# A change to a kernel

A Trainium2 kernel in raw Bass. Each change is traced through the code before it is run; then its result is given, and at the end why.

## The inputs

From the reference program:

~~~python
D_MODEL = 1024
BATCH = 1
SEQ = 256
DEPTH = 1
ATT_HEADS = 8
HEAD_DIM = 64
ATT_WIDTH = ATT_HEADS * HEAD_DIM
MOBA_BLOCK = 256
MOBA_TOPK = 3
MOBA_QCHUNK = 32
REL_BUCKETS = 32
REL_MAX_DIST = 128
SSM_WIDTH = D_MODEL // 2
SSM_GROUP = 16
SSM_GROUPS = SSM_WIDTH // SSM_GROUP
SSM_STATE = 64
DT_MIN = 1e-3
DT_MAX = 1e-1
N_BRANCH = 2
IN_WIDTH = 3 * ATT_WIDTH + SSM_WIDTH + N_BRANCH * D_MODEL
N_EXPERTS = 32
TOP_K = 4
D_FF = D_MODEL
SWIGLU_ALPHA = 1.702
SWIGLU_LIMIT = 7.0
MOE_BLOCK = 256
RMS_EPS = 1e-6
N_MOD = 6
kernel_name = "hybrid_s5_moba_moe_adaln_block"
_drawn_inputs = setup_inputs
def setup_inputs(seed: int = 0) -> dict:
    key = jax.random.key(seed)
    ks = iter(jax.random.split(key, 32))
    f32 = jnp.float32
    L, D, G, P, C = DEPTH, D_MODEL, SSM_GROUPS, SSM_STATE, SSM_GROUP
    def nrm(shape, scale):
        return jax.random.normal(next(ks), shape, f32) * scale
    return {
        "x": nrm((BATCH, SEQ, D), 1.0),
        "c": nrm((BATCH, D), 1.0),
        "rel_bias": nrm((REL_BUCKETS, ATT_HEADS), 0.5),
        "w_ada": nrm((L, D, N_MOD * D), 0.5 * D ** -0.5),
        "b_ada": nrm((L, N_MOD * D), 0.02),
        "g_pre_mix": 1.0 + nrm((L, D), 0.05),
        "g_post_mix": 1.0 + nrm((L, D), 0.05),
        "g_pre_ffn": 1.0 + nrm((L, D), 0.05),
        "g_post_ffn": 1.0 + nrm((L, D), 0.05),
        "w_in": nrm((L, D, IN_WIDTH), D ** -0.5),
        "ssm_a_re": -0.5 + nrm((L, G, P), 0.01),
        "ssm_a_im": math.pi * jnp.arange(P, dtype=f32)[None, None, :] + nrm((L, G, P), 0.01),
        "ssm_log_dt": jax.random.uniform(next(ks), (L, G), f32,
                                         minval=math.log(DT_MIN), maxval=math.log(DT_MAX)),
        "ssm_b_re": nrm((L, G, P, C), (2 * C) ** -0.5),
        "ssm_b_im": nrm((L, G, P, C), (2 * C) ** -0.5),
        "ssm_c_re": nrm((L, G, C, P), (2 * P) ** -0.5 * 4.0),
        "ssm_c_im": nrm((L, G, C, P), (2 * P) ** -0.5 * 4.0),
        "ssm_d": nrm((L, SSM_WIDTH), 1.0),
        "w_glu": nrm((L, SSM_WIDTH, 2 * SSM_WIDTH), SSM_WIDTH ** -0.5),
        "w_ssm_out": nrm((L, SSM_WIDTH, D), SSM_WIDTH ** -0.5),
        "w_att_out": nrm((L, ATT_WIDTH, D), ATT_WIDTH ** -0.5),
        "w_out": nrm((L, D, D), D ** -0.5),
        "w_router": nrm((L, D, N_EXPERTS), D ** -0.5),
        "b_router": nrm((L, N_EXPERTS), 0.01),
        "w_exp_in": nrm((L, N_EXPERTS, D, 2 * D_FF), D ** -0.5),
        "b_exp_in": nrm((L, N_EXPERTS, 2 * D_FF), 0.01),
        "w_exp_out": nrm((L, N_EXPERTS, D_FF, D), D_FF ** -0.5),
        "b_exp_out": nrm((L, N_EXPERTS, D), 0.01),
    }
def setup_inputs(seed=0):
    import zlib
    import numpy as np
    out = dict(_drawn_inputs(seed))
    spreads = {}
    factors = {'g_post_ffn': 4.236,
     'ssm_a_re': 6.972,
     'b_router': 4.014,
     'b_exp_in': 8.0,
     'b_exp_out': 8.0}
    for name, (base, spread) in spreads.items():
        noise = np.random.default_rng([zlib.crc32(name.encode()), seed]).standard_normal(out[name].shape)
        drawn = base * np.exp(spread * noise) if base else spread * noise
        out[name] = __import__('jax').numpy.asarray(drawn.astype(out[name].dtype))
    for name, factor in factors.items():
        out[name] = (out[name] * factor).astype(out[name].dtype)
    return out
~~~

## The kernel

This version passes the check below. Parts that the changes do not touch are left out, as marked.

~~~python
from contextlib import ExitStack
import math
import numpy as np
import concourse.bass as bass
from concourse import mybir
F32 = mybir.dt.float32
F32R = mybir.dt.float32r
I32 = mybir.dt.int32
U32 = mybir.dt.uint32
ALU = mybir.AluOpType
ACT = mybir.ActivationFunctionType
AX = mybir.AxisListType.X
P = 128
D = 1024
T = 256
TT = T // P
KD = D // P
HEADS, HD = 8, 64
# ... lines 19 to 21 left out
GROUPS, GC, GP = 32, 16, 64
ST = GROUPS * GP // P
# ... lines 24 to 33 left out
C_ID, C_ONE, C_TRI, C_IOTA = 0, P, 2 * P, 3 * P
C_EVEN = 4 * P
# ... lines 36 to 43 left out
C_HOT = C_DIAG + NE
N_HOT = 2 * T - 1
C_QUART = C_HOT + N_HOT
C_N = C_QUART + 2 * P
# ... lines 48 to 54 stand in the diff
GATHERS = ["F", "QQHH", "HHH", "QBQ", "HHH", "QBQ", "HHH", "QBQ", "HHH", "QBQ", "HQQ"]
KIND = "".join(GATHERS)
FIRST_OF = [sum(map(len, GATHERS[:g])) for g in range(len(GATHERS) + 1)]
GROUP_OF = [g for g, kinds in enumerate(GATHERS) for _ in kinds]
# ... lines 59 to 81 left out
CHUNK = [sum(2 if q in "FB" else 1 for q in KIND[:p]) for p in range(NE + 1)]
# ... lines 83 to 94 left out
    elif name not in ADA and name[:2] != "wo":
# ... lines 96 to 137 left out
    def do(self, ins):
        ins.then_inc(self.sem, 1)
        self.n += 1
    def settle(self):
        self.eng.wait_ge(self.sem, self.at + self.n)
def build(nc, x, c, rel_bias, w_ada, b_ada, g_pre_mix, g_post_mix, g_pre_ffn, g_post_ffn, w_in,
# ... lines 144 to 147 left out
    with ctx:
# ... lines 149 to 153 left out
        xs = sb("xs", [P, TT, D])
        hT = sb("hT", [P, KD, T])
# ... lines 156 to 162 left out
        with ExitStack() as mixer:
            ring = mixer.enter_context(nc.sbuf_tensor("ring", [P, MIX_SLOTS + 2, PW], F32))
# ... lines 165 to 179 left out
        psum = ctx.enter_context(nc.psum_tensor("psum", [P, 8, 512], F32))
        bank = [psum[:, i, :] for i in range(8)]
        bu_re, bu_im = psum[:, 0:2, 0:T], psum[:, 0:2, T:2 * T]
# ... lines 183 to 187 left out
        ident = cst[:, C_ID:C_ID + P]
# ... lines 189 to 195 left out
        gs_t = xs[:, :, :].rearrange("p a n -> p (a n)").rearrange("p (j t) -> p j t", j=KD)
        gs_flat = xs[:, :, :].rearrange("p a n -> p (a n)")
        vv = carve(1024).rearrange("p (a n) -> p a n", a=TT)
        att_flat = carve(1024)
        attT = att_flat.rearrange("p (j t) -> p j t", j=4)
        ta_flat = carve(2048)
        ga_t = ta_flat.rearrange("p (j t) -> p j t", j=KD)
        ao_flat = carve(2048)
        aoT = ao_flat.rearrange("p (j t) -> p j t", j=KD)
        ssm_flat = carve(3584)
        z_re = [ssm_flat[:, 0:512], ao_flat[:, 0:512]]
        z_im = [ssm_flat[:, 512:1024], ao_flat[:, 512:1024]]
        tp = ssm_flat[:, 1024:1536]
        xre = [ssm_flat[:, 1536 + 1024 * n:2048 + 1024 * n] for n in range(2)]
        xim = [ssm_flat[:, 2048 + 1024 * n:2560 + 1024 * n] for n in range(2)]
        attn_flat = carve(2304)
        bias_m = [attn_flat[:, 384 * n:384 * n + 384] for n in range(2)]
        lg_m = [attn_flat[:, 768 + 384 * n:1152 + 384 * n] for n in range(2)]
        pt_m = [attn_flat[:, 1536 + 384 * n:1920 + 384 * n] for n in range(2)]
        turn_tmp = ao_flat[:, 1024:1536]
        btct = carve(2048)
        BT = btct[:, 0:1024].rearrange("p (r j s) -> p r j s", r=2, j=4)
        CT = btct[:, 1024:2048].rearrange("p (r j s) -> p r j s", r=2, j=4)
        row_g2 = btct[:, 0:1024]
        cond_flat = carve(1024)
        cond_b = cond_flat[:, 0:256].rearrange("p (k m) -> p k m", k=KD)
        firsts = cond_flat[:, 256:256 + P]
        ada_acc = carve(1024).rearrange("p (b n) -> p b n", b=2)
        b_rows = carve(512)
        b_in = qk_flat[:, 0:512].rearrange("p (r s c) -> p r s c", r=2, s=ST)
        b_bar = qk_flat[:, 512:1536].rearrange("p (r s c) -> p r s c", r=2, s=ST)
        b_tmp = qk_flat[:, 1536:1792].rearrange("p (s c) -> p s c", s=ST)
        b_tmp2 = qk_flat[:, 1792:2048].rearrange("p (s c) -> p s c", s=ST)
        c_in = ssm_flat[:, 0:512].rearrange("p (r j s) -> p r j s", r=2, j=4)
        c_pad = ssm_flat[:, 512:1536].rearrange("p (r j s) -> p r j s", r=2, j=4)
        tab_c = ring[:, MIX_SLOTS, :].rearrange("p (s t) -> p s t", s=ST)
        tab_s = ring[:, MIX_SLOTS + 1, :].rearrange("p (s t) -> p s t", s=ST)
        tab_1 = ta_flat.rearrange("p (s t) -> p s t", s=ST)
        tab_2 = ao_flat.rearrange("p (s t) -> p s t", s=ST)
        vrow = attn_flat[0:64, 0:P]
        ldt_in = attn_flat[0:ST, 140:142]
        relb = attn_flat[0:BUCKETS + 1, 128:128 + HEADS]
        bline = attn_flat[0:HEADS, 256:256 + N_HOT]
        junk = ssm_flat[:, 2304:3328]
        hot = ssm_flat[0:BUCKETS + 1, 1600:1600 + N_HOT]
# ... lines 241 to 302 left out
        ada_part, ada_copied, ada_done, ada_emptied, scaled, b_rows_clear = (
            sem("ada_part"), sem("ada_copied"), sem("ada_done"), sem("ada_emptied"), sem("scaled"), sem("b_rows_clear"))
        angle_ready = sem("angle_ready")
        trig_ready, tables_shared, tables_begun, tables_ready, z_ready = (
            sem("trig_ready"), sem("tables_shared"), sem("tables_begun"), sem("tables_ready"), sem("z_ready"))
        bias_out, bias_in = sem("bias_out"), [sem("bias_in0"), sem("bias_in1")]
        moe_in = sem("moe_in")
        fill_done, dve_emptied, act_emptied = sem("fill_done"), sem("dve_emptied"), sem("act_emptied")
# ... lines 311 to 313 left out
        vrow_turned, vcol_ready, cond_ready = sem("vrow_turned"), sem("vcol_ready"), sem("cond_ready")
        dt_ready, theta_ready, sine_ready = sem("dt_ready"), sem("theta_ready"), sem("sine_ready")
        bc_padded, bc_turned, bc_ready = sem("bc_padded"), sem("bc_turned"), sem("bc_ready")
        bline_done, bline_ready = sem("bline_done"), sem("bline_ready")
        squares, rstd_ready, normed = sem("squares"), sem("rstd_ready"), sem("normed")
        h_turned, hT_ready, rT_ready = sem("h_turned"), sem("hT_ready"), sem("rT_ready")
        bu_done, bu_read, x_ready, y_done = sem("bu_done"), sem("bu_read"), sem("x_ready"), sem("y_done")
# ... lines 321 to 368 left out
        def by_tile(v):
            return v.rearrange("p (m t) -> p m t", m=2)
# ... lines 371 to 381 left out
        def double(eng, steps, n, tiles):
# ... lines 383 to 386 left out
            tc, tsn = tab_c[:, tiles, :], tab_s[:, tiles, :]
# ... lines 388 to 407 left out
        def slot(s, k):
            return ring[:, s, :].rearrange("p (k n) -> p k n", k=k)
        block = ctx.enter_context(nc.Block())
        @block.sync
        def _(sp):
# ... lines 413 to 433 left out
            for a in range(TT):
                sp.dma_start(xs[:, a, :], x[0, a * P:(a + 1) * P, :]).then_inc(x_in, 16)
            for n, name in enumerate(MIX):
# ... lines 437 to 442 left out
                if n >= MIX_SLOTS:
                    before = MIX[n - MIX_SLOTS]
                    if before in ADA:
                        sp.wait_ge(ada_part, ADA.index(before) + 1)
                    else:
                        sp.wait_ge(fill_done, used_up(n - MIX_SLOTS))
                src, k = source(name)
                sp.dma_start(slot(s, k), src.rearrange("(k p) n -> p k n", p=P)).then_inc(slot_in[s], 16)
# ... lines 451 to 455 left out
            sp.wait_ge(x_ready, 8)
# ... lines 457 to 459 left out
            for name, s in (("ao", 1), ("so", 2), ("wo0", 3), ("wo1", 0)):
                assert MIX.index(name) % MIX_SLOTS == s
                sp.wait_ge(fill_done, used_up(MIX.index(name)))
# ... lines 463 to 482 left out
            for a in range(TT):
                sp.wait_ge(out_ready, a + 1)
                sp.dma_start(out[0, a * P:(a + 1) * P, :], xs[:, a, :]).then_inc(stored, 16)
            sp.wait_ge(stored, 16 * TT)
        @block.gpsimd
        def _(pool):
            G = Steps(pool, g_step)
            gtt = pool.tensor_tensor
            def gchain(ins):
                G.do(ins)
                G.settle()
# ... lines 494 to 497 left out
            def root(n, bias):
                gchain(pool.tensor_scalar(ms[:, n:n + 1], ss[:, n:n + 1], 1.0 / D, bias, ALU.mult, ALU.add))
                gtt(rstd[:, n:n + 1], ms[:, n:n + 1], nhalf[:, 0:1], ALU.pow).then_inc(rstd_ready, 1)
# ... lines 501 to 504 left out
            G.do(pool.memset(tab_s[:, :, 0:1], 0.0))
            pool.wait_ge(trig_ready, 1)
            G.do(pool.tensor_copy(e_re, ec))
            gchain(pool.tensor_copy(e_im, es))
            for n in range(5):
                level(pool, G, 1 << n)
# ... lines 511 to 514 left out
            def bias_matrix(h):
                if h >= 2:
                    pool.wait_ge(logits_ready, h - 1)
                else:
                    pool.wait_ge(vcol_ready, 1)
                for a, (lo, hi) in enumerate(((0, P), (P, 3 * P))):
                    src = bass.AP(tensor=bias_rows.tensor, offset=h * P * 512 + T - 1 - a * P,
                                  ap=[[511, P], [1, hi - lo]])
                    pool.dma_start(bias_m[h % 2][:, lo:hi], src).then_inc(bias_in[h % 2], 16)
            bias_matrix(0)
            bias_matrix(1)
            pool.wait_ge(angle_ready, 1)
# ... lines 527 to 549 stand in the diff
                for r in range(2):
                    pool.dma_start(b1_raw[(2 * h + r) * NE:(2 * h + r + 1) * NE, :].rearrange("e (g n) -> e g n", g=2),
                                   b_exp_in[0].rearrange("e (g n) -> e g n", g=2)[:, :, 512 * h:512 * h + 512]
                                   ).then_inc(moe_in, 16)
# ... lines 554 to 560 left out
            for a in range(TT):
                pool.dma_start(xs[:, a, :], x[0, a * P:(a + 1) * P, :]).then_inc(x_again, 16)
            for n in range(TT):
                pool.wait_ge(squares, TT + n + 1)
                gchain(gtt(ss[:, n:n + 1], ss_y[:, 2 * n:2 * n + 1], ss_y[:, 2 * n + 1:2 * n + 2], ALU.add))
# ... lines 566 to 569 left out
            for h in range(2):
                low = slice((2 * h + 1) * NE, (2 * h + 2) * NE)
                gtt(b1_hl[low, :], b1_raw[low, :], b1_hl[low, :].bitcast(F32), ALU.subtract).then_inc(b1_ready, 1)
# ... lines 573 to 577 left out
        def _(pe):
            def arrive(name):
                n = MIX.index(name)
                pe.wait_ge(slot_in[n % MIX_SLOTS], 16 * (n // MIX_SLOTS + 1))
                return n % MIX_SLOTS
            def free_bank(f):
                if f >= 2:
                    who, count = emptied(f - 2)
                    pe.wait_ge(emptied_sem[who], count)
                return bank[4 + f % 2]
# ... lines 588 to 590 left out
            pe.transpose(bank[3][:, 0:60], vrow[0:60, :], ident[0:60, 0:60]).then_inc(vrow_turned, 1)
            pe.wait_ge(relb_ready, 16)
            pe.wait_ge(hot_in, 16)
            pe.matmul(bank[6][0:HEADS, 0:N_HOT], relb, hot,
                      start=True, stop=True).then_inc(bline_done, 1)
            def ada_parts(n):
                before = [m for m in range(n) if ADA_BANK[m] == ADA_BANK[n]]
                if before:
                    pe.wait_ge(ada_emptied, before[-1] + 1)
                if n == 0:
                    pe.wait_ge(cond_ready, 1)
                    pe.wait_ge(b_rows_in, 16)
                w = slot(arrive(ADA[n]), 8)
                o = bank[ADA_BANK[n]]
                r = ADA_ROW[ADA[n]]
                for k in range(KD):
# ... lines 607 to 614 stand in the diff
            def features(name, b, k_n, rhs, between=None):
                s = MIX.index(name) % MIX_SLOTS
                f = FILL[(name, b)]
                out_b = free_bank(f)
                w = slot(s, k_n)
                for m in range(2):
                    col = (2 * b + m) * P
                    for k in range(k_n):
                        mm = pe.matmul(out_b[:, m * T:(m + 1) * T], w[:, k, col:col + P], rhs[:, k, :],
# ... lines 624 to 626 left out
                mm.then_inc(fill_done, 1)
            def tokens(name, a, lhs):
                s = MIX.index(name) % MIX_SLOTS
                f = FILL[(name, a)]
                out_b = free_bank(f)
                w = slot(s, 8)
                for k in range(KD):
# ... lines 634 to 673 stand in the diff
                    pe.wait_ge(act_emptied, emptied(FILL[("u", 1)])[1])
                    pe.wait_ge(ada_emptied, 8)
                else:
                    pe.wait_ge(bu_read, n)
                for r in range(2):
                    for m in range(2):
                        st = 2 * n + m
                        j, q = st // 4, st % 4
                        mm = pe.matmul(bank[m][:, r * T:(r + 1) * T], BT[32 * q:32 * q + 32, r, j, :],
                                       uT[32 * q:32 * q + 32, j, :], start=True, stop=True,
                                       tile_position=(32 * q, 0))
                mm.then_inc(bu_done, 1)
            def states_to_outputs(n):
                pe.wait_ge(x_ready, n + 1)
                if n == 0:
                    pe.wait_ge(ada_emptied, 9)
                j = n // 2
                if n % 2 == 0 and j >= 1:
                    pe.wait_ge(y_read, j)
                for m in range(2):
                    st = 2 * n + m
                    q = st % 4
                    o = bank[2][32 * q:32 * q + 32, 0:T]
                    pe.matmul(o, CT[:, 0, j, 32 * q:32 * q + 32], xre[n % 2][:, m * T:(m + 1) * T],
                              start=True, stop=False, tile_position=(0, 32 * q))
                    mm = pe.matmul(o, CT[:, 1, j, 32 * q:32 * q + 32], xim[n % 2][:, m * T:(m + 1) * T],
                                   start=False, stop=True, tile_position=(0, 32 * q))
                mm.then_inc(y_done, 1)
            for n, name in enumerate(("u", "q", "k", "v")):
                arrive(name)
# ... lines 704 to 710 stand in the diff
                    else:
                        ada_sum(4 + n)
            def scores(h):
                if h >= 2:
# ... lines 715 to 718 left out
                o = bank[6 + h % 2]
                for a in range(TT):
                    mm = pe.matmul(o[:, a * P:a * P + (a + 1) * P], qT[r:r + 64, h // 2, a * P:(a + 1) * P],
                                   kT[r:r + 64, h // 2, 0:(a + 1) * P], start=True, stop=True,
# ... lines 723 to 728 stand in the diff
            scores(1)
            ada_sum(9)
            def values(h):
                pe.wait_ge(pT_ready, h + 1)
                if h % 2 == 0 and h >= 2:
                    pe.wait_ge(att_ready, h // 2)
                if h == 0:
                    pe.wait_ge(ada_emptied, 10)
                r = 64 * (h % 2)
                o = bank[3][r:r + 64, 0:T]
                pe.matmul(o, vv[:, 0, h * HD:(h + 1) * HD], pt_m[h % 2][:, 0:T], start=True, stop=False,
                          tile_position=(0, r))
                pe.matmul(o[:, P:T], vv[:, 1, h * HD:(h + 1) * HD], pt_m[h % 2][:, T:3 * P],
                          start=False, stop=True, tile_position=(0, r)).then_inc(pv_done, 1)
            for h in range(HEADS):
                inputs_to_states(h)
                if 0 < h < HEADS - 1:
                    scores(h + 1)
                name = ("ga0", "ga1", "gs0", "gs1")[h // 2]
                if h % 2 == 0:
                    arrive(name)
                features(name, h % 2, 8, hT, (lambda h=h: values(h - 1)) if h else None)
                if h:
                    states_to_outputs(h - 1)
                pe.wait_ge(probs_ready, h + 1)
                for b in range(3):
                    mm = pe.transpose(bank[6 + h % 2][:, b * P:(b + 1) * P], lg_m[h % 2][:, b * P:(b + 1) * P], ident)
                mm.then_inc(p_turned, 1)
# ... lines 757 to 768 stand in the diff
            for b in range(4):
                features("glu", b, 4, uT)
            ada_sum(11)
            pe.wait_ge(glu_ready, 1)
            arrive("so")
# ... lines 774 to 776 left out
            arrive("wo0")
            arrive("wo1")
# ... lines 779 to 781 left out
            def turn_h2(a):
                pe.wait_ge(normed, TT + a + 1)
                for n in range(2):
                    if a:
                        pe.wait_ge(rT_ready, n + 1)
                    for k in range(4):
                        mm = pe.transpose(bank[6 + n][:, k * P:(k + 1) * P],
                                          h2[:, a, (4 * n + k) * P:(4 * n + k + 1) * P], ident)
# ... lines 790 to 795 left out
            pe.wait_ge(ada_emptied, len(ADA))
# ... lines 797 to 852 left out
            def up(p, h):
# ... lines 854 to 861 left out
                for k in range(8):
                    w, free = arrived(p, "in", k)
                    for b in range(2):
# ... lines 865 to 867 left out
                        elif KIND[p] == "H":
                            for n in range(2):
                                mm = pe.matmul(bank[b][64 * n:64 * n + 64, :], rows[:, k, :],
                                               w[:, FF * b + 512 * n:FF * b + 512 * n + 512], start=k == 0, stop=False,
                                               tile_position=(0, 64 * n), skip_group_check=True)
                        else:
                            for n in range(4):
                                mm = pe.matmul(bank[0][32 * n:32 * n + 32, 256 * b:256 * b + 256], rows[:, k, :],
                                               w[:, FF * b + 256 * n:FF * b + 256 * n + 256], start=k == 0 and b == 0, stop=False,
                                               tile_position=(0, 32 * n), skip_group_check=True)
# ... lines 878 to 880 left out
                for b in range(2):
                    if KIND[p] == "Q":
                        for i in range(2):
                            mm = pe.matmul(bank[0][:, 256 * b:256 * b + 256], sel[:, p % 2, i * P:(i + 1) * P],
                                           b1_hl[:, 512 * b + 256 * i:512 * b + 256 * i + 256], start=False, stop=i == 1,
                                           skip_group_check=True)
                    else:
                        half = slice(64 * h, 64 * h + 64) if is_big(p) else slice(0, P)
# ... lines 889 to 891 left out
            def up_first():
# ... lines 893 to 895 left out
                for k in range(8):
                    w, free = arrived(0, "in", k)
                    for b in range(2):
                        for n in range(2):
                            pe.matmul(bank[b][64 * n:64 * n + 64, :], xe[:, 0, k, 0:64],
                                      w[:, FF * b + 512 * n:FF * b + 512 * n + 512], start=k == 0, stop=False,
                                      tile_position=(0, 64 * n), skip_group_check=True)
                    for b in range(2):
                        for n in range(4):
                            mm = pe.matmul(bank[2][32 * n:32 * n + 32, 256 * b:256 * b + 256], xe[:, 0, k, 64:96],
                                           w[:, FF * b + 256 * n:FF * b + 256 * n + 256], start=k == 0 and b == 0, stop=False,
                                           tile_position=(0, 32 * n), skip_group_check=True)
                    mm.then_inc(free, 1)
                pe.wait_ge(sel_ready, 1)
                for b in range(2):
                    mm = pe.matmul(bank[b], sel[:, 0, 0:P], b1_hl[:, 512 * b:512 * b + 512], start=False, stop=True,
                                   skip_group_check=True)
                mm.then_inc(up_done, 1)
                for b in range(2):
                    for i in range(2):
                        mm = pe.matmul(bank[2][:, 256 * b:256 * b + 256], sel[:, 1, i * P:(i + 1) * P],
                                       b1_hl[:, 512 * b + 256 * i:512 * b + 256 * i + 256], start=False, stop=i == 1,
                                       skip_group_check=True)
                mm.then_inc(up_done, 1)
            def down_first(s):
                w, free = arrived(0, "out", s)
                for j in range(2):
                    first, last = s == 0 and j == 0, s == 3 and j == 1
# ... lines 924 to 944 left out
            def down(p, s):
# ... lines 946 to 954 left out
                for j in range(2):
                    first, last = s == 0 and j == 0, s == 3 and j == 1
                    if KIND[p] == "Q":
                        for n in range(4):
                            mm = pe.matmul(bank[2][32 * n:32 * n + 32, 0:256], aT[:, c % 4, j, 32 * s:32 * s + 32],
                                           w[:, D * j + 256 * n:D * j + 256 * n + 256], start=first, stop=last,
                                           tile_position=(0, 32 * n), skip_group_check=True)
# ... lines 962 to 981 left out
            def combine(p):
                pe.wait_ge(pickT_ready, PICKS[p + 1])
                pe.wait_ge(y_copied, p + 1)
                for h in range(2 if KIND[p] == "F" else 1):
                    c, kind = CHUNK[p] + h, like(p, h)
                    for a in range(TT):
                        turned = pickT_of(p, h)[:, a * P:(a + 1) * P]
                        for n in range(4):
# ... lines 990 to 996 left out
                            else:
                                mm = pe.matmul(acc(a, m), turned[rows], y, start=False, stop=p == NE - 1,
                                               tile_position=(rows.start, 0), skip_group_check=True)
# ... lines 1000 to 1041 left out
            with pe.If(more > 0):
                with pe.Fori(0, PASSES * NE) as f:
# ... lines 1044 to 1052 left out
                    for s in range(8):
                        pe.wait_ge(w_in_sem[s], f * 16 + 16 * (sum(n % SLOTS == s for n in range(len(LOADS))) + 1))
                        for b in range(2):
                            for n in range(2):
                                pe.matmul(bank[b][64 * n:64 * n + 64, :], xe[:, 0, s, 0:64],
                                          slot_w(s)[:, FF * b + 512 * n:FF * b + 512 * n + 512], start=s == 0, stop=False,
                                          tile_position=(0, 64 * n), skip_group_check=True)
                    for b in range(2):
                        mm = pe.matmul(bank[b], sel[:, 0, 0:P], b1_hl[:, 512 * b:512 * b + 512], start=False, stop=True,
                                       skip_group_check=True)
# ... lines 1063 to 1070 left out
                    for s in range(4):
                        pe.wait_ge(w_in_sem[8 + s], f * 16 + 16 * (sum(n % SLOTS == 8 + s for n in range(len(LOADS))) + 1))
                        for j in range(2):
                            for n in range(2):
                                mm = pe.matmul(bank[2][64 * n:64 * n + 64, :],
# ... lines 1076 to 1078 left out
                                               skip_group_check=True)
# ... lines 1080 to 1089 left out
        def _(act):
# ... lines 1091 to 1096 left out
            act.dma_start(b_rows[0:len(ADA), :], b_ada.rearrange("o (r n) -> (o r) n", n=512)).then_inc(b_rows_in, 16)
            act.dma_start(row_a[:, :], broadcast(g_pre_mix, 0, D)).then_inc(g_pre_in, 16)
            act.wait_ge(vcol_ready, 1)
# ... lines 1100 to 1108 left out
            act.activation(bline, bank[6][0:HEADS, 0:N_HOT], ACT.Copy).then_inc(bline_ready, 1)
            act.wait_ge(bline_ready, 1)
            act.dma_start(bias_line, bline).then_inc(bias_out, 16)
            def copy_ada(n):
                act.wait_ge(ada_part, n + 1)
                if n >= 2:
                    act.wait_ge(ada_done, n - 1)
                act.activation(ada_acc[:, n % 2, :], bank[ADA_BANK[n]], ACT.Copy).then_inc(ada_copied, 1)
            act.wait_ge(x_in, 16 * TT)
# ... lines 1118 to 1132 stand in the diff
                               ACT.Copy).then_inc(hT_ready, 1)
            def empty(name, b, dst, func=ACT.Copy, scale=1.0):
                f = FILL[(name, b)]
                act.wait_ge(fill_done, f + 1)
                act.activation(dst, bank[4 + f % 2][:, :], func, scale=scale).then_inc(act_emptied, 1)
            def two(view, b):
                return view[:, 2 * b:2 * b + 2, :].rearrange("p k t -> p (k t)")
# ... lines 1140 to 1145 stand in the diff
            copy_ada(9)
            def pair_out(j):
                act.wait_ge(pv_done, 2 * j + 2)
                act.activation(attT[:, j, :], bank[3][:, 0:T], ACT.Copy).then_inc(att_ready, 1)
            for h in range(HEADS):
                act.wait_ge(max_ready, h + 1)
                lo = lg_m[h % 2]
                act.activation(lo[:, 0:P], lo[:, 0:P], ACT.Exp, bias=mx[:, 0:1], accum_out=sums[:, 0:1]).then_inc(exp_done, 1)
                act.activation(lo[:, P:3 * P], lo[:, P:3 * P], ACT.Exp, bias=mx[:, 1:2], accum_out=sums[:, 1:2]).then_inc(exp_done, 1)
                name = ("ga0", "ga1", "gs0", "gs1")[h // 2]
                empty(name, h % 2, two(ga_t, h) if h < 4 else two(gs_t, h - 4), ACT.Tanh, 0.5)
                if h % 2 == 0 and h:
                    pair_out(h // 2 - 1)
                act.wait_ge(p_turned, h + 1)
                act.activation(pt_m[h % 2], bank[6 + h % 2][:, 0:3 * P], ACT.Copy).then_inc(pT_ready, 1)
# ... lines 1161 to 1167 stand in the diff
            copy_ada(11)
            act.wait_ge(gelu_out, 1)
            for b in range(2):
                empty("glu", b, gv[:, 512 * b:512 * b + 512])
            for b in range(2):
                empty("glu", 2 + b, gt_[:, 512 * b:512 * b + 512], ACT.Tanh, 0.25)
            def square_x1(n):
                act.wait_ge(x1_ready, n + 1)
                act.activation(junk, xs[:, n, :], ACT.Square, accum_out=ss[:, n:n + 1]).then_inc(x1_squares, 1)
                act.wait_ge(x1_squares, n + 1)
            for a in range(TT):
                for n in range(2):
                    f = FILL[(f"wo{n}", a)]
                    act.wait_ge(fill_done, f + 1)
# ... lines 1182 to 1189 left out
            def turned(a):
                for n in range(2):
                    act.wait_ge(h_turned, 4 + 2 * a + n + 1)
                    act.activation(rT[:, 4 * n:4 * n + 4, a * P:(a + 1) * P],
                                   bank[6 + n].rearrange("p (k t) -> p k t", k=4), ACT.Copy).then_inc(rT_ready, 1)
# ... lines 1195 to 1201 left out
            act.activation(b1_hl[:, :], b1_raw[:, :], ACT.Copy).then_inc(b1_hi_ready, 1)
# ... lines 1203 to 1207 left out
            act.activation(rgT, bank[2][0:2 * NE, 0:T], ACT.Copy).then_inc(rgT_ready, 1)
            def rows_in(n, in_b):
                act.wait_ge(gathered, n + 1)
                g, k0, k_n = ROUNDS[n]
                act.activation(xe[:, g % 2, k0:k0 + k_n, 0:WIDTH[g]],
                               in_b[:, 0:k_n * WIDTH[g]].rearrange("p (k s) -> p k s", k=k_n), ACT.Copy).then_inc(xe_in, 1)
# ... lines 1214 to 1224 left out
            def pick_in(p, h=0):
                act.wait_ge(pick_turned, PICKS[p] + h + 1)
                act.activation(pickT_of(p, h), bank[3][:, 0:T], ACT.Copy).then_inc(pickT_ready, 1)
            def y_in(p):
                act.wait_ge(y_ready, p + 1)
                for h in range(2 if KIND[p] in "FB" else 1):
                    w = act_width(p, h)
                    src = bank[2 + h] if KIND[p] == "F" else bank[(2, 0)[h]]
                    last = act.activation(y_out[:, (CHUNK[p] + h) % 4, 0:w], src[:, 0:w], ACT.Copy)
                last.then_inc(y_copied, 1)
# ... lines 1235 to 1262 left out
            with act.If(more > 0):
                with act.Fori(0, PASSES * NE) as f:
                    act.wait_ge(x_gathered, f + 1)
                    act.activation(xe[:, 0, :, 0:64], bank[3].rearrange("p (k s) -> p k s", k=8), ACT.Copy)
                    act.activation(pickT[:, 0, :], bank[2][:, 0:T], ACT.Copy).then_inc(x_in_place, 1)
# ... lines 1268 to 1270 left out
                    act.activation(aT[:, 0, :, :].rearrange("p q s -> p (q s)"), bank[3], ACT.Copy).then_inc(x_aT, 1)
                    act.wait_ge(x_y, f + 1)
                    act.activation(y_out[:, 0, :], bank[2], ACT.Copy).then_inc(x_copied, 1)
            act.wait_ge(normed, 3 * TT)
# ... lines 1275 to 1279 left out
        def _(dve):
            V = Steps(dve, v_step)
            tt, ts, stt = dve.tensor_tensor, dve.tensor_scalar, dve.scalar_tensor_tensor
            def chain(ins):
                V.do(ins)
                V.settle()
            dve.memset(b_rows, 0.0).then_inc(b_rows_clear, 1)
# ... lines 1287 to 1290 left out
            dve.tensor_copy(vcol, bank[3][:, 0:60]).then_inc(vcol_ready, 1)
            dve.wait_ge(vcol_ready, 1)
# ... lines 1293 to 1300 left out
            tt(rho, lam, ldt, ALU.mult).then_inc(theta_ready, 1)
# ... lines 1302 to 1327 left out
            dve.memset(b_bar, 0.0).then_inc(v_step, 1)
# ... lines 1329 to 1333 left out
            for r, (a, b, op) in enumerate(((0, 1, ALU.subtract), (1, 0, ALU.add))):
                V.do(tt(b_tmp, b_in[:, a, :, :], over_c(zre), ALU.mult))
                chain(tt(b_tmp2, b_in[:, b, :, :], over_c(zim), ALU.mult))
                for g in range(2):
                    rows = slice(64 * g, 64 * g + 64)
                    last = tt(b_bar[rows, r, :, GC * g:GC * g + GC], b_tmp[rows], b_tmp2[rows], op)
                    if r == 0 or g == 0:
                        chain(last)
            last.then_inc(bc_padded, 1)
            for r in range(2):
                for g in range(2):
                    last = ts(c_pad[:, r, :, 64 * g:64 * g + 64], c_in[:, r, :, :], cst[:, C_EVEN + g:C_EVEN + g + 1],
                              1.0 if r == 0 else -1.0, ALU.mult, ALU.mult)
            last.then_inc(bc_padded, 1)
            def empty_ada(n):
                name = ADA[n]
                src = bank[ADA_BANK[n]]
                dve.wait_ge(ada_done, n + 1)
                v = slice(512 * (name[3] == "b"), 512 * (name[3] == "b") + 512)
                if name[:2] == "sh":
                    dve.tensor_copy(row_b[:, v], src).then_inc(ada_emptied, 1)
# ... lines 1355 to 1358 left out
                stt(row[:, v], src, 1.0 if name[:2] == "sc" else 0.0, row[:, v], ALU.add, ALU.mult).then_inc(ada_emptied, 1)
# ... lines 1360 to 1362 left out
            dve.wait_ge(ada_emptied, 2)
            for a in range(TT):
                last = stt(xs[:, a, :], xs[:, a, :], rstd[:, a:a + 1], row_a[:, :], ALU.mult, ALU.mult)
            last.then_inc(scaled, 1)
            dve.wait_ge(scaled, 1)
# ... lines 1368 to 1375 stand in the diff
            dve.sem_inc(ada_emptied, 2)
            dve.wait_ge(tables_begun, 1)
            for n in (5, 6):
# ... lines 1379 to 1382 left out
            double(dve, V, T // 2, slice(0, ST // 2))
            V.settle()
            dve.sem_inc(tables_ready, 1)
            for n in range(6, 10):
                empty_ada(n)
            def skip(j):
                dve.wait_ge(y_done, 2 * j + 2)
# ... lines 1390 to 1396 stand in the diff
                zr3, zi3 = by_tile(zr), by_tile(zi)
                dve.wait_ge(bu_done, n + 1)
                if n == 4:
                    dve.wait_ge(tables_shared, 1)
                if n >= 2:
                    dve.wait_ge(x_ready, n - 1)
                V.do(tt(zr3, bu_re, tc, ALU.mult))
                V.do(tt(zi3, bu_im, tc, ALU.mult))
                chain(tt(tp3, bu_im, tsn, ALU.mult))
                chain(tt(zr3, zr3, tp3, ALU.add))
# ... lines 1407 to 1412 stand in the diff
                    decay = rho[:, 2 * n + m:2 * n + m + 1].broadcast_to([P, T])
                    for z in (zr, zi):
                        v = z[:, m * T:(m + 1) * T]
                        last = dve.tensor_tensor_scan(v, decay, v, 0.0, ALU.mult, ALU.add)
                        if m == 0 or z is zr:
# ... lines 1418 to 1423 stand in the diff
                dve.wait_ge(y_read, 4)
                chain(tt(gt_, yv, yv, ALU.mult))
                chain(ts(gt_, gt_, 0.044715, 1.0, ALU.mult, ALU.add))
                tt(gt_, gt_, yv, ALU.mult).then_inc(gelu_in, 1)
            def head(h):
# ... lines 1429 to 1432 left out
                lo = lg_m[h % 2]
                stt(lo, bank[6 + h % 2][:, 0:3 * P], HD ** -0.5, bias_m[h % 2], ALU.mult, ALU.add).then_inc(logits_ready, 1)
                dve.wait_ge(logits_ready, h + 1)
# ... lines 1436 to 1441 stand in the diff
                ts(lo[:, P:3 * P], lo[:, P:3 * P], m2[:, 1:2], None, ALU.mult).then_inc(probs_ready, 1)
# ... lines 1443 to 1449 stand in the diff
            stt(yv, gt_, 1.0, yv, ALU.add, ALU.mult).then_inc(gelu_out, 1)
            dve.wait_ge(act_emptied, emptied(FILL[("ao", 3)])[1])
            chain(stt(ao_flat, ta_flat, 1.0, ao_flat, ALU.add, ALU.mult))
# ... lines 1453 to 1455 left out
            for b in range(4):
                f = FILL[("so", b)]
                v = slice(512 * b, 512 * b + 512)
                dve.wait_ge(fill_done, f + 1)
                stt(gs_flat[:, v], gs_flat[:, v], 1.0, bank[4 + f % 2][:, :], ALU.add, ALU.mult).then_inc(dve_emptied, 1)
                dve.wait_ge(dve_emptied, emptied(f)[1])
                stt(ao_flat[:, v], gs_flat[:, v], 0.25, ao_flat[:, v], ALU.mult, ALU.add).then_inc(merged_ready, 1)
            dve.wait_ge(x_again, 16 * TT)
            dve.wait_ge(ada_emptied, len(ADA))
            for a in range(TT):
# ... lines 1466 to 1468 left out
                tt(xs[:, a, :], xs[:, a, :], y_sb[:, a, :], ALU.add).then_inc(x1_ready, 1)
                dve.wait_ge(rstd_ready, TT + 2 * a + 2)
                chain(stt(h2[:, a, :], xs[:, a, :], rstd[:, a:a + 1], row_a[:, :], ALU.mult, ALU.mult))
                tt(h2[:, a, :], h2[:, a, :], row_b[:, :], ALU.add).then_inc(normed, 1)
# ... lines 1473 to 1523 left out
            tt(over, key_col, over, ALU.is_gt).then_inc(over_ready, 1)
# ... lines 1525 to 1551 left out
            def pick_gates(p, h=0):
# ... lines 1553 to 1556 left out
                for a in range(TT):
                    last = ts(pick_g[:, a, :].rearrange("p (o s) -> p o s", s=cap), spread(nth, P // cap),
# ... lines 1559 to 1561 left out
                last.then_inc(pick_g_ready, 1)
            def select(p):
                if p:
                    dve.wait_ge(up_done, CHUNK[max(p - 1, 1)])
                for h in range(2 if KIND[p] == "F" else 1):
                    mask = {"B": ones, "H": cst[:, C_HALF:C_HALF + P], "Q": quart[:, :]}[like(p, h)]
                    last = ts(sel[:, (p + h) % 2, 0:mask.shape[1]], mask, pos[:, p:p + 1], None, ALU.mult)
                last.then_inc(sel_ready, 1)
# ... lines 1570 to 1638 left out
            dve.sem_inc(normed, TT)
            dve.wait_ge(squares, 3 * TT)
            for a in range(TT):
# ... lines 1642 to 1645 left out
                tt(xs[:, a, :], xs[:, a, :], y_fin[:, a, :], ALU.add).then_inc(out_ready, 1)
# ... lines 1647 to 1666 left out
~~~

## The check

Each version is built for the chip and then run in the instruction-level simulator with its race detector on. The run must end, and the outputs must be finite and agree with the reference within bounds. A version can fail by a data race, a semaphore race, a deadlock, NaN or inf, wrong values, a read of memory that it has not written, or a refusal by the build. The simulator fills memory that was never written with NaN and refuses most reads of bytes that still belong to an earlier tile.

## Change 1, to the kernel above

~~~diff
--- before.py
+++ after.py
@@ -48,7 +48,7 @@
 MIX = ["sc1a", "sc1b", "sh1a", "sh1b", "u", "gt1a", "q", "gt1b", "k", "sh2a", "v", "sh2b", "sc2a", "sc2b",
        "ga0", "ga1", "gs0", "gs1", "gt2a", "glu", "gt2b", "ao", "so", "wo0", "wo1"]
 ADA = ["sc1a", "sc1b", "sh1a", "sh1b", "gt1a", "gt1b", "sh2a", "sh2b", "sc2a", "sc2b", "gt2a", "gt2b"]
-ADA_BANK = [4, 5, 4, 5, 2, 3, 0, 1, 2, 3, 0, 1]
+ADA_BANK = [4, 5, 6, 4, 6, 7, 0, 1, 2, 3, 0, 1]
 ADA_ROW = {n: 2 * ["sh1", "sc1", "gt1", "sh2", "sc2", "gt2"].index(n[:3]) + (n[3] == "b") for n in ADA}
 MIX_SLOTS = 4
 PW = 4096
@@ -527,23 +527,9 @@
             double(pool, G, T // 2, slice(ST // 2, ST))
             G.settle()
             pool.sem_inc(tables_shared, 1)
-            pool.wait_ge(tables_ready, 1)
-            for n in range(8):
-                tc = tab_c[:, 2 * n:2 * n + 2, :]
-                tsn = tab_s[:, 2 * n:2 * n + 2, :]
-                xr3, xi3, t3, zr3, zi3 = (by_tile(v) for v in (xre[n % 2], xim[n % 2], turn_tmp, z_re[n % 2], z_im[n % 2]))
-                if n + 2 < HEADS:
-                    bias_matrix(n + 2)
-                pool.wait_ge(z_ready, n + 1)
-                if n >= 2:
-                    pool.wait_ge(y_done, n - 1)
-                G.do(gtt(xr3, zr3, tc, ALU.mult))
-                G.do(gtt(t3, zi3, tsn, ALU.mult))
-                gchain(gtt(xi3, zi3, tc, ALU.mult))
-                gchain(gtt(xr3, xr3, t3, ALU.subtract))
-                gchain(gtt(t3, zr3, tsn, ALU.mult))
-                gtt(xi3, xi3, t3, ALU.add).then_inc(x_ready, 1)
-                pool.wait_ge(x_ready, n + 1)
+            for n in range(2, HEADS):
+                bias_matrix(n)
+            pool.wait_ge(x_ready, 8)
             pool.dma_start(row_g2, broadcast(g_post_ffn, 0, D)).then_inc(g_post_in, 16)
             pool.wait_ge(y_done, 8)
             for h in range(2):
@@ -607,8 +593,11 @@
                     q = k % 4
                     pe.matmul(o[32 * q:32 * q + 32, :], cond_b[:, k, :], w[:, k, :], start=k < 4, stop=False,
                               tile_position=(0, 32 * q), skip_group_check=True)
-                pe.matmul(o[0:32, :], ident[:, r:r + 32], b_rows, start=False, stop=True,
-                          tile_position=(0, 0), skip_group_check=True).then_inc(ada_part, 1)
+                for q in range(4):
+                    v = slice(P * q, P * q + P)
+                    mm = pe.matmul(o[32 * q:32 * q + 32, v], ident[:, r:r + 32], b_rows[:, v], start=False, stop=True,
+                                   tile_position=(0, 32 * q), skip_group_check=True)
+                mm.then_inc(ada_part, 1)
             def ada_sum(n):
                 pe.wait_ge(ada_copied, n + 1)
                 pe.matmul(bank[ADA_BANK[n]], firsts, ada_acc[:, n % 2, :], start=True, stop=True).then_inc(ada_done, 1)
@@ -634,40 +623,53 @@
                     mm = pe.matmul(out_b[:, :], lhs[:, k, a * P:(a + 1) * P], w[:, k, :],
                                    start=k == 0, stop=k == KD - 1)
                 mm.then_inc(fill_done, 1)
-            for n in range(2):
-                ada_parts(n)
-                ada_sum(n)
-            pe.wait_ge(bc_padded, 1)
-            for r in range(2):
-                for j in range(4):
-                    mm = pe.transpose(bank[r][:, j * P:(j + 1) * P],
-                                      b_bar[:, r, 4 * j:4 * j + 4, :].rearrange("p s c -> p (s c)"), ident)
-            mm.then_inc(bc_turned, 1)
-            pe.wait_ge(bc_padded, 2)
-            pe.wait_ge(vcol_ready, 1)
-            for r in range(2):
-                for j in range(4):
-                    mm = pe.transpose(bank[2 + r][:, j * P:(j + 1) * P], c_pad[:, r, j, :], ident)
-            mm.then_inc(bc_turned, 1)
-            ada_parts(2)
-            ada_sum(2)
-            ada_parts(3)
-            ada_sum(3)
-            for g in range(4):
-                if g == 0:
-                    pe.wait_ge(normed, 1)
-                    pe.wait_ge(bline_ready, 1)
-                if g == 2:
-                    pe.wait_ge(normed, 2)
-                if g >= 2:
-                    pe.wait_ge(hT_ready, g - 1)
+            def turn_bc():
+                pe.wait_ge(bc_padded, 1)
+                for r in range(2):
+                    for j in range(4):
+                        mm = pe.transpose(bank[r][:, j * P:(j + 1) * P],
+                                          b_bar[:, r, 4 * j:4 * j + 4, :].rearrange("p s c -> p (s c)"), ident)
+                mm.then_inc(bc_turned, 1)
+                pe.wait_ge(bc_padded, 2)
+                pe.wait_ge(vcol_ready, 1)
+                for r in range(2):
+                    for j in range(4):
+                        mm = pe.transpose(bank[2 + r][:, j * P:(j + 1) * P], c_pad[:, r, j, :], ident)
+                mm.then_inc(bc_turned, 1)
+            def turn_h(g):
                 for kk in range(2):
                     for a in range(TT):
                         k = 2 * g + kk
                         mm = pe.transpose(bank[6 + g % 2][:, kk * T + a * P:kk * T + (a + 1) * P],
                                           xs[:, a, k * P:(k + 1) * P], ident)
                 mm.then_inc(h_turned, 1)
-            pe.wait_ge(hT_ready, 4)
+            ada_parts(0)
+            ada_parts(1)
+            ada_sum(0)
+            ada_sum(1)
+            pe.wait_ge(bline_ready, 1)
+            ada_parts(2)
+            ada_parts(3)
+            ada_sum(2)
+            ada_sum(3)
+            pe.wait_ge(normed, 1)
+            turn_h(0)
+            turn_h(1)
+            wu = slot(arrive("u"), 8)
+            out_u = free_bank(0)
+            for half in range(2):
+                if half:
+                    pe.wait_ge(normed, 2)
+                    for g in (2, 3):
+                        pe.wait_ge(hT_ready, g - 1)
+                        turn_h(g)
+                for k in range(4 * half, 4 * half + 4):
+                    pe.wait_ge(hT_ready, k // 2 + 1)
+                    for m in range(2):
+                        mm = pe.matmul(out_u[:, m * T:(m + 1) * T], wu[:, k, m * P:(m + 1) * P], hT[:, k, :],
+                                       start=k == 0 and m == 0, stop=k == 7, skip_group_check=True)
+            mm.then_inc(fill_done, 1)
+            turn_bc()
             def inputs_to_states(n):
                 if n == 0:
                     pe.wait_ge(bc_ready, 2)
@@ -704,7 +706,7 @@
                 for b in range(2):
                     if name == "v":
                         tokens(name, b, hT)
-                    else:
+                    elif name != "u" or b:
                         features(name, b, 8, hT)
                     if b == 0:
                         ada_parts(4 + n)
@@ -723,6 +725,7 @@
                                    tile_position=(r, 0))
                 mm.then_inc(s_done, 1)
             ada_parts(8)
+            pe.wait_ge(ada_emptied, 6)
             scores(0)
             ada_sum(8)
             ada_parts(9)
@@ -757,12 +760,13 @@
             pe.wait_ge(bu_read, 8)
             ada_parts(10)
             values(HEADS - 1)
-            states_to_outputs(7)
             ada_sum(10)
             pe.wait_ge(att_ready, 4)
             arrive("ao")
             for b in range(4):
                 features("ao", b, 4, attT)
+                if b == 1:
+                    states_to_outputs(7)
             ada_parts(11)
             arrive("glu")
             pe.wait_ge(gelu_out, 1)
@@ -1118,15 +1122,8 @@
             for n in range(TT):
                 act.activation(junk, xs[:, n, :], ACT.Square, accum_out=ss[:, n:n + 1]).then_inc(squares, 1)
                 act.wait_ge(squares, n + 1)
-            copy_ada(0)
-            copy_ada(1)
-            for m, dst in enumerate((BT, CT)):
-                act.wait_ge(bc_turned, m + 1)
-                for r in range(2):
-                    last = act.activation(dst[:, r, :, :].rearrange("p j s -> p (j s)"), bank[2 * m + r], ACT.Copy)
-                last.then_inc(bc_ready, 1)
-            copy_ada(2)
-            copy_ada(3)
+            for n in range(4):
+                copy_ada(n)
             for g in range(4):
                 act.wait_ge(h_turned, g + 1)
                 act.activation(hT[:, 2 * g:2 * g + 2, :].rearrange("p k t -> p (k t)"), bank[6 + g % 2][:, :],
@@ -1140,6 +1137,12 @@
             for n, name in enumerate(("u", "q", "k", "v")):
                 for b in range(2):
                     empty(name, b, vv[:, b, :] if name == "v" else two({"u": uT, "q": qT, "k": kT}[name], b))
+                    if name == "u" and b == 0:
+                        for m, dst in enumerate((BT, CT)):
+                            act.wait_ge(bc_turned, m + 1)
+                            for r in range(2):
+                                last = act.activation(dst[:, r, :, :].rearrange("p j s -> p (j s)"), bank[2 * m + r], ACT.Copy)
+                            last.then_inc(bc_ready, 1)
                     if b == 0:
                         copy_ada(4 + n)
             copy_ada(8)
@@ -1161,7 +1164,7 @@
             copy_ada(10)
             pair_out(HEADS // 2 - 1)
             for b in range(4):
-                if b == 1:
+                if b == 3:
                     act.wait_ge(gelu_in, 1)
                     act.activation(gt_, gt_, ACT.Tanh, scale=GELU_C).then_inc(gelu_th, 1)
                 empty("ao", b, two(aoT, b))
@@ -1368,8 +1371,9 @@
             def shift(half):
                 dve.wait_ge(ada_done, 3 + half)
                 v = slice(512 * half, 512 * half + 512)
-                V.do(tt(xs[:, 0, v], xs[:, 0, v], bank[4 + half], ALU.add))
-                tt(xs[:, 1, v], xs[:, 1, v], bank[4 + half], ALU.add).then_inc(normed, 1)
+                shifts = bank[ADA_BANK[2 + half]]
+                V.do(tt(xs[:, 0, v], xs[:, 0, v], shifts, ALU.add))
+                tt(xs[:, 1, v], xs[:, 1, v], shifts, ALU.add).then_inc(normed, 1)
             shift(0)
             shift(1)
             dve.wait_ge(normed, 2)
@@ -1390,7 +1394,7 @@
                 stt(uT[:, j, :], uT[:, j, :], dcol[:, j:j + 1], bank[2][:, 0:T],
                     ALU.mult, ALU.add).then_inc(y_read, 1)
             tp3 = by_tile(tp)
-            def scan(n):
+            def rotate(n):
                 tc = tab_c[:, 2 * n:2 * n + 2, :]
                 tsn = tab_s[:, 2 * n:2 * n + 2, :]
                 zr, zi = z_re[n % 2], z_im[n % 2]
@@ -1407,6 +1411,8 @@
                 tt(tp3, bu_re, tsn, ALU.mult).then_inc(bu_read, 1)
                 dve.wait_ge(bu_read, n + 1)
                 chain(tt(zi3, zi3, tp3, ALU.subtract))
+            def scan(n):
+                zr, zi = z_re[n % 2], z_im[n % 2]
                 if n >= 3 and n % 2:
                     skip((n - 3) // 2)
                 for m in range(2):
@@ -1418,6 +1424,19 @@
                             V.do(last)
                 last.then_inc(z_ready, 1)
                 dve.wait_ge(z_ready, n + 1)
+            def turn_back(n):
+                tc = tab_c[:, 2 * n:2 * n + 2, :]
+                tsn = tab_s[:, 2 * n:2 * n + 2, :]
+                xr3, xi3, t3, zr3, zi3 = (by_tile(v) for v in (xre[n % 2], xim[n % 2], turn_tmp, z_re[n % 2], z_im[n % 2]))
+                if n >= 2:
+                    dve.wait_ge(y_done, n - 1)
+                V.do(tt(xr3, zr3, tc, ALU.mult))
+                V.do(tt(t3, zi3, tsn, ALU.mult))
+                chain(tt(xi3, zi3, tc, ALU.mult))
+                chain(tt(xr3, xr3, t3, ALU.subtract))
+                chain(tt(t3, zr3, tsn, ALU.mult))
+                tt(xi3, xi3, t3, ALU.add).then_inc(x_ready, 1)
+                dve.wait_ge(x_ready, n + 1)
             yv = uT.rearrange("p j t -> p (j t)")
             def gelu():
                 skip(3)
@@ -1436,6 +1455,8 @@
                 V.do(dve.reduce_max(m1[:, 0:1], lo[:, 0:P], AX))
                 chain(dve.reduce_max(m1[:, 1:2], lo[:, P:3 * P], AX))
                 ts(mx, m1[:, 0:2], -1.0, None, ALU.mult).then_inc(max_ready, 1)
+            def normalise(h):
+                lo = lg_m[h % 2]
                 dve.wait_ge(exp_done, 2 * h + 2)
                 chain(dve.reciprocal(m2[:, 0:2], sums))
                 V.do(ts(lo[:, 0:P], lo[:, 0:P], m2[:, 0:1], None, ALU.mult))
@@ -1443,7 +1464,10 @@
                 V.settle()
             for h in range(HEADS):
                 head(h)
+                rotate(h)
+                normalise(h)
                 scan(h)
+                turn_back(h)
             gelu()
             empty_ada(10)
             dve.wait_ge(gelu_th, 1)
~~~

### Trace

1. The diff, hunk by hunk.
- `ADA_BANK` becomes `[4,5,6,4,6,7,0,1,2,3,0,1]`. Its four changed entries now name PSUM banks 6, 4, 6 and 7.
- gpsimd: the turn-back arithmetic and the `tables_ready` wait go. `bias_matrix(2..7)` and a wait for `x_ready` 8 remain.
- `ada_parts`: the bias row becomes four 32-row, 128-column matmuls.
- PE opening: `turn_bc`, `turn_h`, a reordered start, and an inline first `u` fill into `free_bank(0)`.
- PE loop: `features("u", 0)` is skipped. There is a new wait for `ada_emptied` 6 before `scores(0)`.
- PE end: `states_to_outputs(7)` moves after the second `ao` fill.
- ACT: `copy_ada(0..3)` run together, the BT/CT copies follow the first `u` emptying, and the tanh waits at `b == 3`.
- DVE: `shift` takes its bank from `ADA_BANK`. `scan` is split into `rotate` and `scan`, `turn_back` takes over the turn-back arithmetic from gpsimd, and `head` is split into `head` and `normalise`.

2. The opening, for deadlock. PE does parts 0 and 1 (banks 4, 5). ACT copies both without an `ada_done` wait because n < 2. Sums 0 and 1 follow. `ada_parts(2)` goes to bank 6, whose earlier contents were the bline matmul. `pe.wait_ge(bline_ready, 1)` stands before it, and ACT increments that on its read of bank 6. `ada_parts(3)` has before = [0], so it waits for `ada_emptied` 1, which `empty_ada(0)` gives after `ada_done` 1. `copy_ada(2)` and `copy_ada(3)` need `ada_done` 1 and 2, both already issued. No cycle.

3. Bias rows split by quadrant. Main parts k < 4 start each quadrant of the bank over 32 partitions, and k >= 4 accumulate. The new matmuls write `o[32q:32q+32, v]` with `start=False`, output partition 32q matching tile column 32q. Each column block receives the bias exactly once over the four quadrants. `firsts` then sums the partial rows. Its contents are set in lines left out, but if it selects row 0 of each quadrant, the total is unchanged. `b_rows` is covered by `b_rows_in` at n == 0. This closes on those lines.

4. Bank 6 between `shift(0)` and `turn_h(0)`. `shift(0)` reads `bank[ADA_BANK[2]]` = bank 6, and its last instruction increments `normed`. PE waits for `normed` 1 and then transposes into bank 6. `turn_h(1)` writes bank 7, which nobody else holds. `turn_h(2)` waits for `hT_ready` 1 and `turn_h(3)` for 2, the ACT reads of banks 6 and 7. Both half 0 groups read columns 0:512 only, the half `shift(0)` finished. Closed.

5. Bank 4 between `shift(1)` and the first `u` fill. `shift(1)` waits for `ada_done` 4 and reads `bank[ADA_BANK[3]]` = bank 4 twice, incrementing `normed` to 2 on the second. On PE, `out_u = free_bank(0)`: f = 0 is under 2, so no wait is made, and `return bank[4 + f % 2]` gives bank 4. Is this write held until `shift(1)` has read? At half = 0, k = 0 the only wait is `pe.wait_ge(hT_ready, 1)`. That comes from ACT after `h_turned` 1, which comes after `normed` 1, that is, after `shift(0)` only. `arrive("u")` is a slot wait: the printed load waits for `ada_part` 1. The wait `pe.wait_ge(normed, 2)` stands under `if half:`, after eight matmuls have written bank 4, the first with `start=True`. So PE writes bank 4 against DVE reads of bank 4 with no semaphore between. The Trainium skill's PSUM page states that a TensorE write and a VectorE read on one bank and quadrant at once is a collision, and its overview page that the engines have independent streams. In time `shift(1)` would often finish first, but that is only pace.

6. Remaining openers. `ada_parts(4)` uses bank 6, after `hT_ready` 4 (waited at k = 6) and `ada_emptied` 3, given by `dve.sem_inc(ada_emptied, 2)`. `ada_parts(5)` on bank 7 follows too. Banks 0 to 3 hold BT/CT turns. ACT reads them after emptying `u` 0 and before emptying `u` 1. The second `q` fill (f = 3) waits for the latter, and `ada_parts(6)` on bank 0 comes later. Closed.

7. The head loop. For h, DVE: `head`, `rotate` (needs `bu_done` h+1, issued first in PE trip h), `normalise` (ACT exp), `scan`, `turn_back` (needs `y_done` h-1). For h = 2, `y_done` 1 comes from `states_to_outputs(0)` in PE trip 1. For h = 7, `y_done` 6 comes from trip 6. PE's trip h waits for `x_ready` h through `states_to_outputs(h-1)`, produced in DVE trip h-1. The skip at n = 3 needs `y_done` 2. No cycle. The tables of states 8 and up are covered by `tables_shared` at n == 4, and DVE itself made the lower half. Pool's `bias_matrix(7)` needs `logits_ready` 6. Fine.

8. End of the mixer. `z_re[1]` is `ao_flat[:, 0:512]`, `z_im[1]` is `ao_flat[:, 512:1024]`, and `turn_tmp` is `ao_flat[:, 1024:1536]`. `turn_back(7)` reads and writes these. ACT's `empty("ao", 0, two(aoT, 0))` writes `ao_flat` columns 0:512, and b = 1 writes 512:1024. Is `x_ready` 8 reached first? Formerly `states_to_outputs(7)`, with `pe.wait_ge(x_ready, n + 1)`, came before the `ao` fills. Now it follows the second. What remains ahead of the `ao` 0 fill is `bu_read` 8 (inside `rotate(7)`), the waits of `ada_parts(10)` and `ada_sum(10)`, `values(7)` through `pT_ready` 8 (after `normalise(7)`), `att_ready` 4, `arrive("ao")` and the wait in `free_bank`. All the compute ones precede `scan(7)` and `turn_back(7)` on DVE. ACT's printed lines wait only for `fill_done`. The ring load of `ao` has six lines left out before its wait, so a wait for `x_ready` there cannot be excluded, though the printed `sp.wait_ge(x_ready, 8)` follows that loop. As printed, ACT overwrites `z_re[1]` and `z_im[1]` while DVE scans and rotates them: a second race, and one with long DVE work inside the window.

9. The tanh at b == 3: `gelu_in` needs `y_done` 8, issued after the second `ao` fill. Fills 2 and 3 need ACT to empty 0 and 1, which come before the tanh. No deadlock.

10. Weighing. No stall is found in the printed order. The bank 4 overlap of step 5 is met first and rests wholly on printed lines: `free_bank(0)` is bank 4, `ADA_BANK[3]` is 4, and the `normed` 2 wait comes after the first writes. The step 8 race on `ao_flat` comes later and could also bend values. The forecast is a data race reported by the detector.

Verdict before the run: it fails with a data race (chance of passing: 5 in 100).

### Result

The version failed with a data race.

~~~text
PsumBankConflict: PSUM bank conflict (core 0): PE WRITE(psum) and the earlier DVE READ(psum) both use PSUM bank 4, partitions 0-31, and nothing orders them: the earlier instruction is DVE instruction #54 and engine PE is only synchronized with DVE instructions through #52.
Prior Instruction I-8598 : DVE TensorTensor out=[dt.float32@xs_set+1536:[[2048, 128], [1, 512]]] in=[dt.float32@xs_set+1536:[[2048, 128], [1, 512]], dt.float32@psum_set+2048:[[4096, 128], [1, 512]]] op=AluOpType.add  update:S[normed]++1
Current Instruction I-3066 :  PE Matmult wait:S[hT_ready]>=1 out=[dt.float32@psum_set+2048:[[4096, 128], [1, 256]]] in=[dt.float32@hT_set:[[2048, 128], [1, 256]], dt.float32@ring_set:[[24576, 128], [1, 128]]] start_tensor_calc=True stop_tensor_calc=False tile_size=(128, 128) tile_position=(0, 0) 
~~~

## Trying a fix

Step 5 found this: PE matmul I-3066 writes bank 4 after `hT_ready` 1, unordered with DVE read I-8598 (#54) in `shift(1)`. Bank 5 for `sh1b` keeps the early `u` start. Step 8's race needs an ACT wait; `turn_tmp` likely shares Pool's `tab_2` scratch.

~~~diff
--- before.py
+++ after.py
@@ -49,5 +49,5 @@
        "ga0", "ga1", "gs0", "gs1", "gt2a", "glu", "gt2b", "ao", "so", "wo0", "wo1"]
 ADA = ["sc1a", "sc1b", "sh1a", "sh1b", "gt1a", "gt1b", "sh2a", "sh2b", "sc2a", "sc2b", "gt2a", "gt2b"]
-ADA_BANK = [4, 5, 6, 4, 6, 7, 0, 1, 2, 3, 0, 1]
+ADA_BANK = [4, 5, 6, 5, 6, 7, 0, 1, 2, 3, 0, 1]
 ADA_ROW = {n: 2 * ["sh1", "sc1", "gt1", "sh2", "sc2", "gt2"].index(n[:3]) + (n[3] == "b") for n in ADA}
 MIX_SLOTS = 4
@@ -1164,4 +1164,5 @@
             copy_ada(10)
             pair_out(HEADS // 2 - 1)
+            act.wait_ge(x_ready, 8)
             for b in range(4):
                 if b == 3:
@@ -1431,4 +1432,6 @@
                 if n >= 2:
                     dve.wait_ge(y_done, n - 1)
+                if n == 0:
+                    dve.wait_ge(tables_shared, 1)
                 V.do(tt(xr3, zr3, tc, ALU.mult))
                 V.do(tt(t3, zi3, tsn, ALU.mult))
~~~

`ada_parts(3)` now waits for `ada_emptied` 2, fed by sum 1 already issued; the second `u` fill reaches bank 5 after `normed` 2. ACT's `x_ready` 8 wait depends on no later ACT work. The `tables_shared` wait orders Pool's likely `tab_2` use before `turn_back(0)`, and through `x_ready` later writes of `ta_flat`. No cycle is visible; left-out aliases remain the main risk. Chance of passing: 77 in 100.

The patched version passed the check.

The patched version passed in the simulator; it was not run on a chip. It cures the bank 4 fault and keeps the early `u` fill. It orders more in three places: `ada_parts(3)` waits for `ada_emptied` 2 instead of 1, ACT holds the first `ao` emptying for `x_ready` 8, and DVE holds `turn_back(0)` for `tables_shared` 1. The `tables_shared` wait rests on a guess at left-out lines.

## Why change 1 failed

The deciding rule is in the Trainium skill's PSUM page: a TensorE write and a VectorE read of one bank and quadrant at once collide, giving an error and wrong data. A semaphore wait protects only against accesses that must have finished before its count can be reached. In the kernel before the change, PE waited for `hT_ready` 4 before any fill, and `h_turned` 3 and 4 came after `normed` 2. A run on a chip could fail in that way whenever the two overlap.

The trace in hindsight. The forecast of a data race was right, and step 5 decided it. Step 8's second fault is not shown by this run; the patched version orders it with ACT's wait for `x_ready` 8.

Step 7 left a gap: `turn_back(0)` writes `turn_tmp` in `ao_flat`, which `tab_2` also names. Pool's doubling of the upper tiles likely uses it; those lines are left out. Before the change, Pool did both in its own order. The patched version adds `dve.wait_ge(tables_shared, 1)` at `n == 0`. Step 3's `firsts` and step 8's ring load rested on left-out lines.

To carry over. When a fill moves earlier or a PSUM bank assignment changes, list the last readers of that bank and check that a wait before the first matmul into it can be met only after those reads have finished, directly or through a chain of other waits. When work moves from one engine to another, look up every alias of its scratch and who still uses it.
